# A change to a kernel

A Trainium2 kernel in raw Bass. Each change is traced through the code before it is run; then its result is given, and at the end why.

## The inputs

From the reference program:

~~~python
D_MODEL = 1024
BATCH = 1
SEQ = 512
DEPTH = 1
GRID_W = 64
HEAD_DIM = 64
ATTN_WIDTH = D_MODEL // 2
N_ATTN_HEADS = ATTN_WIDTH // HEAD_DIM
N_KV_HEADS = N_ATTN_HEADS // 4
KV_WIDTH = N_KV_HEADS * HEAD_DIM
SSM_WIDTH = D_MODEL // 2
SSM_HEAD_DIM = 64
SSM_HEADS = SSM_WIDTH // SSM_HEAD_DIM
SSM_GROUPS = 2
SSM_STATE = 128
SSM_CHUNK = 128
CONV_K = 5
XBC_WIDTH = SSM_WIDTH + 2 * SSM_GROUPS * SSM_STATE
D_MIX = ATTN_WIDTH + SSM_WIDTH
IN_SPLITS = (ATTN_WIDTH,
             ATTN_WIDTH + KV_WIDTH,
             ATTN_WIDTH + 2 * KV_WIDTH,
             ATTN_WIDTH + 2 * KV_WIDTH + SSM_WIDTH,
             ATTN_WIDTH + 2 * KV_WIDTH + SSM_WIDTH + XBC_WIDTH)
IN_WIDTH = IN_SPLITS[-1] + 2 * SSM_HEADS
Q_BLOCK = 128
ROPE_THETA = 10000.0
ROPE_AXIS_DIM = HEAD_DIM // 2
N_EXPERTS = 32
TOP_K = 4
D_EXPERT = D_MODEL
SWIGLU_LIMIT = 7.0
SWIGLU_ALPHA = 1.702
MOE_BLOCK = 128
EPS = 1e-6
kernel_name = "hymba_ssd_axial_gqa_moe_encoder"
_drawn_inputs = setup_inputs
def setup_inputs(seed: int = 0) -> dict:
    key = jax.random.key(seed)
    ks = jax.random.split(key, 24)
    f32 = jnp.float32
    nrm = lambda k, shape, s: jax.random.normal(k, shape, f32) * s
    gain = lambda k, shape: 1.0 + 0.02 * jax.random.normal(k, shape, f32)
    dt0 = jnp.exp(jax.random.uniform(ks[7], (DEPTH, 2, SSM_HEADS), f32) * (math.log(0.1) - math.log(0.001)) + math.log(0.001))
    return {
        "x": nrm(ks[0], (BATCH, SEQ, D_MODEL), 1.0),
        "norm_mix": gain(ks[1], (DEPTH, D_MODEL)),
        "w_in": nrm(ks[2], (DEPTH, D_MODEL, IN_WIDTH), D_MODEL ** -0.5),
        "q_norm": gain(ks[3], (DEPTH, HEAD_DIM)),
        "k_norm": gain(ks[4], (DEPTH, HEAD_DIM)),
        "conv_w": nrm(ks[5], (DEPTH, CONV_K, XBC_WIDTH), CONV_K ** -0.5),
        "conv_b": nrm(ks[6], (DEPTH, XBC_WIDTH), 0.02),
        "dt_bias": dt0 + jnp.log(-jnp.expm1(-dt0)),
        "a_log": jnp.log(jax.random.uniform(ks[8], (DEPTH, 2, SSM_HEADS), f32, 1.0, 16.0)),
        "d_skip": gain(ks[9], (DEPTH, SSM_HEADS)),
        "ssm_norm": gain(ks[10], (DEPTH, SSM_WIDTH)),
        "attn_norm": gain(ks[11], (DEPTH, ATTN_WIDTH)),
        "w_out": nrm(ks[12], (DEPTH, D_MIX, D_MODEL), D_MIX ** -0.5),
        "norm_ffn": gain(ks[13], (DEPTH, D_MODEL)),
        "w_router": nrm(ks[14], (DEPTH, D_MODEL, N_EXPERTS), D_MODEL ** -0.5),
        "b_router": nrm(ks[15], (DEPTH, N_EXPERTS), 0.01),
        "w_gate": nrm(ks[16], (DEPTH, N_EXPERTS, D_MODEL, D_EXPERT), D_MODEL ** -0.5),
        "b_gate": nrm(ks[17], (DEPTH, N_EXPERTS, D_EXPERT), 0.01),
        "w_up": nrm(ks[18], (DEPTH, N_EXPERTS, D_MODEL, D_EXPERT), D_MODEL ** -0.5),
        "b_up": nrm(ks[19], (DEPTH, N_EXPERTS, D_EXPERT), 0.01),
        "w_down": nrm(ks[20], (DEPTH, N_EXPERTS, D_EXPERT, D_MODEL), D_EXPERT ** -0.5),
        "b_down": nrm(ks[21], (DEPTH, N_EXPERTS, D_MODEL), 0.01),
    }
def setup_inputs(seed=0):
    import zlib
    import numpy as np
    out = dict(_drawn_inputs(seed))
    spreads = {}
    factors = {'d_skip': 13.317, 'b_router': 2.782, 'b_gate': 8.0, 'b_up': 24.381, 'b_down': 8.0}
    for name, (base, spread) in spreads.items():
        noise = np.random.default_rng([zlib.crc32(name.encode()), seed]).standard_normal(out[name].shape)
        drawn = base * np.exp(spread * noise) if base else spread * noise
        out[name] = __import__('jax').numpy.asarray(drawn.astype(out[name].dtype))
    for name, factor in factors.items():
        out[name] = (out[name] * factor).astype(out[name].dtype)
    return out
~~~

## The kernel

This version passes the check below. Parts that the changes do not touch are left out, as marked.

~~~python
import concourse.bass as bass
from concourse import mybir
from collections import namedtuple
from contextlib import ExitStack
import numpy as np
F32 = mybir.dt.float32
F32R = mybir.dt.float32r
I32 = mybir.dt.int32
U32 = mybir.dt.uint32
ALU = mybir.AluOpType
ACT = mybir.ActivationFunctionType
AX = mybir.AxisListType
P = 128
SEQ, DM = 512, 1024
NT = SEQ // P
KT = DM // P
HD = 64
NH, NKV = 8, 2
SH, SG, SN = 8, 2, 128
HPG = SH // SG
AW = NH * HD
KVW = NKV * HD
SW = SH * HD
GW = SW // SG
# ... lines 25 to 31 left out
NE, TOPK = 32, 4
# ... lines 33 to 36 left out
IW = 52
# ... lines 38 to 40 left out
SLOT = 4096
# ... lines 42 to 49 left out
FIXED = 2
# ... lines 51 to 71 left out
VISITS, AT = visits()
# ... lines 73 to 105 left out
            out += [(2, j - 1, r) for r in range(PIECES)]
    return out + [(2, NE - 1, r) for r in range(PIECES)]
TURNING = turning_uses()
# ... lines 109 to 115 stand in the diff
C_GM = C_REP + P
C_EPS = C_GM + MAX_GROUPS
C_ROW = C_EPS + 1
# ... lines 119 to 129 left out
def constants():
# ... lines 131 to 155 left out
    first = np.maximum(FIXED - row, 0) * f(1 << 15) - row
# ... lines 157 to 161 left out
def units():
# ... lines 163 to 165 left out
    u += ["q0", "kv0", "q1", "kv1"] + [f"cs{c}" for c in range(NT)] + ["tq0", "tk0"]
# ... lines 167 to 169 left out
    u += ["z1", "z2", "z3", "tq3", "tk3"]
    for c in range(NT):
        u += decay_units(c + 1) + [f"yd{c}"] + [f"sf{c}"] * (c < NT - 1) + [f"sb{c}"] * (c > 0)
# ... lines 173 to 202 stand in the diff
def hybrid_layer(nc, d, out, hn):
    ctx = ExitStack()
    with ctx:
        def sem(name):
            return ctx.enter_context(nc.semaphore(name))
        big = ctx.enter_context(nc.sbuf_tensor("ring", [P, 8 * SLOT], F32))
        ring, rows = big[:, 0:6 * SLOT], big[:, 6 * SLOT:8 * SLOT]
# ... lines 210 to 212 left out
        def take(n):
            at[0] += n
            assert at[0] <= REST, at[0]
            return rest[:, at[0] - n:at[0]]
        def cut(ap, *sizes):
            names = "abcd"[:len(sizes)]
            return ap.rearrange(f"p ({' '.join(names)}) -> p {' '.join(names)}", **dict(zip(names, sizes)))
        const = take(C_END)
        c_le, c_ge, c_gt, c_lt, ident, ones, iota = (const[:, n * P:(n + 1) * P] for n in range(7))
# ... lines 222 to 230 left out
        dtb, alog, dsk = take(2 * SH), take(2 * SH), take(SH)
# ... lines 232 to 235 left out
        pc_att, pc_ssm, pc_ffn = pcol[:, 56:60], pcol[:, 60:64], pcol[:, 64:72]
# ... lines 237 to 243 left out
        probs = [xsb_w[:, n * 512:n * 512 + 512] for n in range(4)]
# ... lines 245 to 252 left out
        posm = cut(vs_w[:, NT * NE * 2:NT * NE * 3], NT, NE)
# ... lines 254 to 258 left out
        xs = cut(xs_w, NT, SW)
# ... lines 260 to 262 left out
        xpad_w = take(2 * (SEQ + CONV - 1))
        xpad = cut(xpad_w, 2, SEQ + CONV - 1)
        ytmp = [xpad_w[:, n * 512:n * 512 + 512] for n in range(2)]
        QKW = (NH + NKV) * HD
        qk_w = take(3 * QKW + 2 * KVW)
        qk, qk2, qk3 = (qk_w[:, n * QKW:(n + 1) * QKW] for n in range(3))
# ... lines 269 to 275 stand in the diff
        mixsT = [cut(xc_w[:, n * 512:n * 512 + 512], SH // 2, P) for n in (4, 5)]
        ssq = take(NT); rstd = take(NT)
        dt_w = take(4 * NT * 16)
        dtr, dta, dtv, da = (cut(dt_w[:, n * NT * 16:(n + 1) * NT * 16], NT, 16) for n in range(4))
        ex = cut(take(NT * 48), NT, 48)
# ... lines 281 to 286 stand in the diff
        nmx = take(NT); ws = cut(take(NT * TOPK), NT, TOPK); wsum = take(NT); wrec = take(NT)
        items_f = cut(take(2 * IW), 2, IW)
        expert_i, over_i = take(NE), take(IW)
        over_n = take(1)
        idx_g = [take(1) for _ in range(2)]
        pay = [cut(take(NT * 2), NT, 2) for _ in range(2)]
        dmask = [cut(take(MAX_GROUPS * 2), MAX_GROUPS, 2) for _ in range(2)]
# ... lines 294 to 309 left out
        msk = cut(rt[:, 4, :], NT, NE)
# ... lines 311 to 316 left out
        x1 = cut(ring[:, SLOT:2 * SLOT], NT, DM)
# ... lines 318 to 320 left out
        ydsb = cut(ring[:, 2 * SLOT + 3072:2 * SLOT + 5120], NT, SW)
        w_out_s = cut(ring[:, 7 * 2048:9 * 2048], KT // 2, DM)
        ta = ring[:, 9 * 2048:10 * 2048]
        w_out_a = cut(ring[:, 10 * 2048:12 * 2048], KT // 2, DM)
        xn = cut(xc_w[:, 0:2 * DM], 2, DM)
        xd = [[w[:, n * 512:n * 512 + 512] for n in range(4)] for w in (ta, rows[:, 0:2048])]
        hrw = ta[:, 0:DM]
# ... lines 328 to 332 left out
        pair = [ctx.enter_context(nc.psum_tensor(f"pair{n}", [P, 1024], F32)) for n in range(4)]
        bank = [pair[n // 2][:, n % 2 * 512:n % 2 * 512 + 512] for n in range(8)]
# ... lines 335 to 340 left out
        def wait_full(eng, u):
            turn, b = where[u]
            eng.wait_ge(psum_full[b], turn + 1)
            return bank[b]
        def freed(ins, u):
            ins.then_inc(psum_free[where[u][1]], 1)
        def wait_taken(eng, u):
            turn, b = where[u]
            eng.wait_ge(psum_free[b], turn + 1)
# ... lines 350 to 352 left out
        s_woa, s_wos, s_wr, s_gffn = sem("w_out_attn_in"), sem("w_out_ssd_in"), sem("w_router_in"), sem("gain_ffn_in")
        s_xr = [sem(f"x{t}_again") for t in range(NT)]
        s_rstd, s_xn, s_pad0 = sem("rstd_ready"), sem("xn_ready"), sem("pads_zeroed")
        s_act, s_dve = sem("act_chain"), sem("dve_chain")
# ... lines 357 to 359 left out
        s_xdt, s_prev = sem("xdt_ready"), sem("prev_ready")
        s_qss, s_qrs, s_rot = sem("qk_copied"), sem("qk_rstd"), sem("qk_rotated")
        s_qsq = sem("qk_squares")
        s_zsig = sem("z_sigmoid")
        s_nb = sem("row_max")
        s_of, s_ofree = sem("attn_full"), sem("attn_taken")
# ... lines 366 to 372 stand in the diff
        s_wrg = sem("router_gained")
        s_key, s_prm, s_ovf = sem("keys_compared"), sem("order_columns"), sem("overflow_columns")
        s_tab, s_over, s_pay = sem("order_ready"), sem("overflow_ready"), sem("payload_ready")
# ... lines 376 to 392 left out
        hn_d = hn
# ... lines 394 to 396 left out
        def over(ap, k):
            return ap.unsqueeze(2).to_broadcast([P, ap.shape[1], k])
# ... lines 399 to 414 left out
        visit_at = [[visit(v) for v in vs_] for vs_ in AT]
# ... lines 416 to 490 left out
        def _(sp):
            def load(n, e):
                m, j, r = STREAM[n]
                turn, slot = at_piece[m, j, r]
                if turn:
                    piece_used(sp, n - NRING)
                sp.dma_start(pieces[slot], piece_source(m, e, r)).then_inc(s_raw[slot], 16)
            sp.dma_start(const, d["const"]).then_inc(s_const, 16)
            for t in range(NT):
                sp.dma_start(xsb[:, t, :], x_d[t]).then_inc(s_x[t], 16)
            for name, r0, n in (("norm_mix", 0, 8), ("conv_b", 8, 8), ("conv_w", 16, 40),
# ... lines 502 to 507 left out
                sp.dma_start(praw[r0:r0 + n, :], src).then_inc(s_par, 16)
            for n, (a, b) in enumerate(((XBC0, INW), (0, Z0), (Z0, XBC0))):
                sp.dma_start(w_in[:, :, a:b], w_in_d[:, :, a:b]).then_inc(s_win[n], 16)
                if n == 2:
                    sp.dma_start(w_out_a, w_out_d[:, 0:KT // 2, :]).then_inc(s_woa, 16)
                if n == 0:
                    for dst, src in ((dtb, d["dt_bias"][0].rearrange("a h -> (a h)")),
# ... lines 515 to 517 left out
                        sp.dma_start(dst, bc(src)).then_inc(s_rows, 16)
            wait_full(sp, f"z{NT - 1}")
            sp.dma_start(w_out_s, w_out_d[:, KT // 2:KT, :]).then_inc(s_wos, 16)
            for t in range(NT):
                sp.dma_start(x1[:, t, :], x_d[t]).then_inc(s_xr[t], 16)
            wait_full(sp, f"tk{NT - 1}")
            sp.dma_start(wr, d["w_router"][0].rearrange("(k p) n -> p k n", p=P)).then_inc(s_wr, 16)
            load(0, 0)
            load(1, 0)
            wait_full(sp, f"yd{NT - 1}")
            wait_full(sp, f"sb{NT - 1}")
            sp.dma_start(gffn, bc(d["norm_ffn"][0])).then_inc(s_gffn, 16)
            load(2, 0)
            load(3, 0)
            def store(t):
# ... lines 533 to 558 stand in the diff
            load(12, STREAM[12][1])
            store(NT - 1)
            for n in (13, 14):
                load(n, STREAM[n][1])
            sp.wait_ge(s_ost, 16 * NT)
            sp.wait_ge(s_hst, 16 * NT)
            wait_full(sp, f"lg{NT - 1}")
# ... lines 566 to 568 left out
            for n in range(NRING, len(STREAM)):
                m, j, r = STREAM[n]
                if j not in held:
                    if j == FIXED:
                        sp.wait_ge(s_tab, 1)
                    held[j] = position_expert(sp, j)
                load(n, held[j])
            sp.wait_ge(s_over, 1)
            def over_loads(q):
                sp.wait_ge(s_done, q + 1)
                e = over_expert(sp, q)
                for m in range(3):
                    src = d[BIASES[m]][0, e]
                    for k in range(NQ):
                        sp.dma_start(bias_x[k * TOK:(k + 1) * TOK, m * QW:(m + 1) * QW],
                                     bc(src[k * QW:(k + 1) * QW], TOK)).then_inc(s_bover, 16)
                for m in range(3):
                    for r in range(PIECES):
                        turn, slot = over_piece(q, m * PIECES + r)
                        sp.dma_start(pieces[slot], piece_source(m, e, r)).then_inc(s_raw[slot], 16)
# ... lines 589 to 594 stand in the diff
            for c in range(NT):
                for di, mask in enumerate((c_gt, c_lt)):
                    for g in range(SG):
# ... lines 598 to 601 left out
                            wait_full(pool, f"xT{NT - 1}b")
                        nc.gpsimd.tensor_tensor(
                            out=sm[k % 2], in0=times(mask, HPG),
# ... lines 605 to 623 stand in the diff
            nc.gpsimd.tensor_tensor(out=wr, in0=wr, in1=over(pc_ffn, NE), op=ALU.mult).then_inc(s_wrg, 1)
            wait_full(pool, f"yf{NT - 1}")
            wait_full(pool, f"os{NT - 1}b")
            nc.gpsimd.memset(xc_w[:, 2 * DM:4 * DM], 0.0).then_inc(s_zero, 1)
            pool.wait_ge(s_zero, 1)
            pool.wait_ge(s_of, NPAIR)
            p = nc.gpsimd
            p.tensor_copy(payload[:, :, :, 0], over(tok_c, NE)).then_inc(s_pay, 1)
            pool.wait_ge(s_hst, 16 * NT)
# ... lines 633 to 643 left out
            def scatter(vi):
# ... lines 645 to 648 left out
                for g in range(vi.G):
                    p.indirect_dma_start(
                        out=out_rows, out_offset=bass.IndirectOffsetOnAxis(ap=sidx[vi.ring][:, g:g + 1].bitcast(I32), axis=0),
                        in_=yrow_b[vi.b][:, g * QW:(g + 1) * QW], in_offset=None, bounds_check=SEQ * NQ - 1, oob_is_err=False,
                        compute_op=ALU.add).then_inc(s_scat, 16)
# ... lines 654 to 663 left out
            pool.wait_ge(s_ost, 16 * NT)
# ... lines 665 to 682 left out
        def _(act):
            chain = [0]
            def link(ins):
                chain[0] += 1
                ins.then_inc(s_act, 1)
                act.wait_ge(s_act, chain[0])
# ... lines 689 to 697 left out
            rms(rstd, ssq, DM).then_inc(s_rstd, 1)
# ... lines 699 to 723 left out
            def take_qkv(t):
# ... lines 725 to 732 left out
                nc.scalar.activation(qk2, qk, ACT.Square).then_inc(s_qsq, 1)
                act.wait_ge(s_qss, t + 2)
                rms(qrs, qss, HD).then_inc(s_qrs, 1)
# ... lines 736 to 773 left out
            for c in range(NT):
# ... lines 775 to 778 left out
                copy_out(f"yd{c}", ydsb[:, c, :])
            def weights(t):
                act.wait_ge(s_rt, t + 1)
# ... lines 782 to 794 stand in the diff
                        wait_full(act, f"p{s - 2}b")
                    for h in range(2):
                        ps = wait_full(act, f"s{s}{'ab'[h]}")
                        head = s % 4 * 2 + h
# ... lines 799 to 844 stand in the diff
                if back := before_turned(vi):
                    wait_unit(act, back.units[1])
                for h in range(2):
# ... lines 848 to 866 left out
            def weigh(vi):
                wait_unit_taken(act, vi.units[2])
                for g in range(vi.G):
                    y = yrow_b[vi.b][:, g * QW:(g + 1) * QW]
                    ins = nc.scalar.activation(y, y, ACT.Copy, scale=wv[vi.ring][:, g:g + 1])
                ins.then_inc(s_y, 1)
# ... lines 873 to 896 left out
        def _(dve):
            v = nc.vector
            chain = [0]
            def link(ins):
                chain[0] += 1
                ins.then_inc(s_dve, 1)
                dve.wait_ge(s_dve, chain[0])
            def tt(out, a, b, op=ALU.mult):
                return v.tensor_tensor(out=out, in0=a, in1=b, op=op)
            link(v.memset(xpad[:, :, 0:2], 0.0))
            v.memset(xpad[:, :, 2 + SEQ:4 + SEQ], 0.0).then_inc(s_pad0, 1)
            ps = wait_full(dve, "par")
            freed(v.tensor_copy(pcol, ps[:, 0:NPAR]), "par")
            wait_taken(dve, "par")
            for t in range(NT + 1):
                if t < NT:
# ... lines 913 to 915 left out
                    v.tensor_scalar(out=xn[:, t % 2, :], in0=xsb[:, t, :], scalar1=rstd[:, t:t + 1], scalar2=None,
                                    op0=ALU.mult).then_inc(s_xn, 1)
# ... lines 918 to 940 left out
            for n, ch in enumerate(CHANNELS):
# ... lines 942 to 945 left out
                for j in range(1, CONV):
                    ins = v.scalar_tensor_tensor(out=acc, in0=xpad[:, n % 2, j:j + SEQ],
# ... lines 948 to 957 left out
            def rotate(t):
                dve.wait_ge(s_qsq, t + 1)
                v.tensor_reduce(out=qss, in_=cut(qk2, 10, HD), axis=AX.X, op=ALU.add).then_inc(s_qss, 1)
# ... lines 961 to 966 left out
                for axis in range(2):
                    for x in range(2):
                        o = axis * 32 + x * 16
                        i_ = axis * 32 + (1 - x) * 16
                        ins = tt(cut(qk3, 10, HD)[:, :, o:o + 16], cut(qk, 10, HD)[:, :, i_:i_ + 16],
# ... lines 972 to 975 left out
                tt(qk3[:, 0:AW], qk3[:, 0:AW], qk2[:, 0:AW], ALU.add).then_inc(s_rot, 1)
            def by_head(ap):
                return cut(ap, SH, HD)
            seg = [0]
            def chunk(c):
# ... lines 981 to 996 left out
                tt(by_head(xwb), by_head(xdtb), over(ex[:, c, 24:32], HD)).then_inc(s_xdt, 1)
                wait_taken(dve, f"cb{c}")
                for di in range(2):
                    for g in range(SG):
                        k = seg[0]
                        wait_taken(dve, f"sg{c}{'fb'[di]}{g}")
                        if c >= 2 and k % 4 == 0:
                            wait_full(dve, f"yd{c - 2}")
                        tt(gdec[c % 2][k % 4], eseg[k % 2], times(cbm[:, di, g * P:(g + 1) * P], HPG)).then_inc(s_g, 1)
# ... lines 1006 to 1030 left out
            def carry_back():
                link(tt(by_head(ytmp[0]), by_head(prevb[2]), over(ex[:, 2, 40:48], HD)))
                link(tt(prevb[1], prevb[1], ytmp[0], ALU.add))
                link(tt(by_head(ytmp[0]), by_head(prevb[1]), over(ex[:, 1, 40:48], HD)))
# ... lines 1035 to 1049 stand in the diff
                else:
                    wait_full(dve, f"tk{NT - 1}")
                tt(mixs[i % 2], ytmp[0], zs[:, i, :]).then_inc(s_ys, 1)
            def choose(t):
                link(v.tensor_copy(ixf[:, t, :], ix8[:, t, :].bitcast(U32)))
                link(tt(chosen[:, t, :, :], times(iota[:, 0:NE], TOPK), over(ixf[:, t, 0:TOPK], NE), ALU.is_equal))
                v.tensor_reduce(out=msk[:, t, :], in_=chosen[:, t, :, :].rearrange("p k e -> p e k"), axis=AX.X,
                                op=ALU.add).then_inc(s_cnt, 1)
            def weigh(t):
                dve.wait_ge(s_rte, t + 1)
                link(v.reciprocal(wrec[:, t:t + 1], wsum[:, t:t + 1]))
                link(v.tensor_scalar(out=ws[:, t, :], in0=ws[:, t, :], scalar1=wrec[:, t:t + 1], scalar2=None,
                                     op0=ALU.mult))
                link(tt(weighed[:, t, :, :], chosen[:, t, :, :], over(ws[:, t, :], NE)))
                link(v.tensor_reduce(out=payload[:, t, :, 1], in_=weighed[:, t, :, :].rearrange("p k e -> p e k"),
                                     axis=AX.X, op=ALU.add))
            def place(out, before_, mask):
                return v.scalar_tensor_tensor(out=out, in0=cut(before_, out.shape[1], NE), scalar=1.0, in1=mask,
                                              op0=ALU.add, op1=ALU.mult)
            def onehot_tiles(vi, e, tiles):
                c = vi.G * TOK
                buf = cut((onehot_x if vi.off else onehot)[:, 0:NT * c], NT, c)
# ... lines 1072 to 1084 stand in the diff
                    for h in range(2):
                        ps = wait_full(dve, f"s{s}{'ab'[h]}")
                        ins = v.reduce_max(nb[s % 2][:, h:h + 1], ps[:, :], AX.X)
# ... lines 1088 to 1163 stand in the diff
                    wait_taken(dve, f"lg{t}")
                    link(v.max(m8[:, t, :], lg[:, t, :]))
# ... lines 1166 to 1171 stand in the diff
            freed(place(posm[:, NT - 1:NT, :], ps[:, 0:NE], msk[:, NT - 1:NT, :]), "cum")
            wait_taken(dve, "cum")
            def onehots(vi, e, tiles=range(NT)):
# ... lines 1175 to 1179 left out
            def index(vi):
# ... lines 1181 to 1184 left out
                v.tensor_scalar(out=idx_g[vi.b][0:c, :].bitcast(I32), in0=ps[0:c, 0:1], scalar1=FAR, scalar2=None,
                                op0=ALU.add).then_inc(s_idx, 1)
                v.tensor_tensor(out=dmask[vi.b][0:c, 0:vi.G, :],
                                in0=ps[0:c, 0:2].unsqueeze(1).to_broadcast([c, vi.G, 2]),
                                in1=gm_c[0:c, 0:vi.G].unsqueeze(2).to_broadcast([c, vi.G, 2]),
                                op=ALU.mult).then_inc(s_tfree[use[1]], 1)
# ... lines 1191 to 1200 left out
            def plus_bias(vi, dst, m):
                turn, n = vi.units[m]
                ps = wait_unit(dve, vi.units[m])
                tt(by_group(dst, vi), by_group(ps, vi), times(bias_x[:, m * QW:(m + 1) * QW], vi.G),
                   ALU.add).then_inc(s_ufree[n], 1)
# ... lines 1206 to 1216 left out
            def up(vi, lk):
# ... lines 1218 to 1224 left out
                v.scalar_tensor_tensor(out=ub[:, 0:w], in0=ub[:, 0:w], scalar=1.0, in1=sg_rows(vi)[:, 0:w], op0=ALU.add,
                                       op1=ALU.mult).then_inc(s_act_, 1)
# ... lines 1227 to 1282 left out
            for n in range(2):
                ins = v.tensor_scalar(out=rhs2[:, n, :], in0=ident[:, 0:IW], scalar1=icol[:, 2 + n:3 + n], scalar2=None,
# ... lines 1285 to 1346 left out
        def _(pe):
            T = nc.tensor
            def begin(u):
                turn, b = where[u]
                if turn:
                    pe.wait_ge(psum_free[b], turn)
                return bank[b]
            def end(ins, u):
                ins.then_inc(psum_full[where[u][1]], 1)
            def transposes(u, ins_):
                ps = begin(u)
                for n, a in enumerate(ins_):
                    k = a.shape[0]
                    last = T.transpose(ps[:, n * P:n * P + k], a, ident[0:k, 0:k])
                end(last, u)
# ... lines 1362 to 1448 left out
            for c in range(NT):
                decays(c + 1)
                wait_taken(pe, f"tb{c}")
                pe.wait_ge(s_xdt, c + 1)
# ... lines 1453 to 1468 left out
            def attend(p):
                i, j = divmod(p, 4)
                if i and j == 0:
                    pe.wait_ge(s_ofree, i)
                for h in range(2):
                    wait_taken(pe, f"p{p}{'ab'[h]}")
                kv = 2 * j // (NH // NKV)
                for kt in range(NT):
                    for h in range(2):
                        last = T.matmul(bank[7][h * HD:(h + 1) * HD, j * P:(j + 1) * P], vs[:, kt, kv * HD:(kv + 1) * HD],
                                        probsT[p % 2 * 2 + h][:, kt, :], start=(kt == 0), stop=(kt == NT - 1))
                last.then_inc(s_of, 1)
            def out_half(u, src, w, h, between=None):
                ps = begin(u)
                for k in range(KT // 2):
                    if between and k in between:
                        between[k]()
                    last = T.matmul(ps[:, :], src[:, k, :], w[:, k, h * 512:h * 512 + 512],
                                    start=(k == 0), stop=(k == KT // 2 - 1))
                end(last, u)
            def attn_squares(t):
                pe.wait_ge(s_sq, t + 1)
# ... lines 1491 to 1504 left out
            for s in range(STEPS):
                if s < NPAIR:
                    i, j = divmod(s, 4)
                    pss = [begin(f"s{s}{h}") for h in "ab"]
                    for h in range(2):
# ... lines 1510 to 1535 stand in the diff
                            ps = begin(f"{name}{c}")
                            for g in range(SG):
# ... lines 1538 to 1567 stand in the diff
                    for k in range(KT):
                        if k == KT // 2:
                            wait_taken(pe, f"th{t}b")
                        last = T.matmul(ps[:, 0:NE], hrT[:, k, :], wr[:, k, :], start=(k == 0), stop=(k == KT - 1))
                    end(last, f"lg{t}")
# ... lines 1573 to 1576 left out
            def turned(ins, use):
                ins.then_inc(s_tfull[use[1]], 1)
# ... lines 1579 to 1723 left out
def kernel(**inputs):
# ... lines 1725 to 1734 left out
    hn = nc.dram_tensor("normed_rows", (SEQ, DM), F32, kind="Internal").ap()
# ... lines 1736 to 1738 left out
~~~

## The check

Each version is built for the chip and then run in the instruction-level simulator with its race detector on. The run must end, and the outputs must be finite and agree with the reference within bounds. A version can fail by a data race, a semaphore race, a deadlock, NaN or inf, wrong values, a read of memory that it has not written, or a refusal by the build. The simulator fills memory that was never written with NaN and refuses most reads of bytes that still belong to an earlier tile.

## Change 1, to the kernel above

~~~diff
--- before.py
+++ after.py
@@ -109,7 +109,7 @@
 UNITS = product_units()
 STREAM = weight_stream()
 SETS = 3
-RING_AT = (0, 1, 12, 13, 16, 4, 5, 6, 7, 8, 2, 14, 15, 10, 11, 3, 9)
+RING_AT = (0, 1, 12, 13, 16, 4, 5, 6, 2, 7, 8, 14, 15, 10, 11, 3, 9)
 OVER_USES = [("d", 0), ("r", 0), ("x", 0), ("x", 1), ("a", 0), ("a", 1)]
 C_LE, C_GE, C_GT, C_LT, C_ID, C_ONE, C_IOTA = (n * P for n in range(7))
 C_REP = 7 * P
@@ -173,30 +173,31 @@
     for s in range(STEPS):
         if s < NPAIR:
             u += [f"s{s}a", f"s{s}b"]
-        if 1 <= s <= NPAIR:
-            u += [f"p{s - 1}a", f"p{s - 1}b"]
-        if turn_at(s, RS, 4) is not None:
-            u += [f"rs{turn_at(s, RS, 4)}"]
-        if turn_at(s, TS, 2) is not None:
-            u += [f"ts{turn_at(s, TS, 2)}"]
-        if turn_at(s, YO, 2) is not None:
-            i = turn_at(s, YO, 2)
+        if 0 <= s - PT < NPAIR:
+            u += [f"p{s - PT}a", f"p{s - PT}b"]
+        if (i := turn_at(s, RS, 4)) is not None:
+            u += [f"rs{i}"]
+        if (i := turn_at(s, TS, 3)) is not None:
+            u += [f"ts{i}"]
+        if (i := turn_at(s, YO, 3)) is not None:
             u += [f"yf{i}"] * (i > 0) + [f"yb{i}"] * (i < NT - 1)
-        if turn_at(s, OS, 2) is not None:
-            u += [f"os{turn_at(s, OS, 2)}{h}" for h in "ab"]
-        for first, names in ((OP, ("an{}", "op{}a", "op{}b", "th{}a")), (TH, ("th{}b",)), (LG, ("lg{}",))):
-            if turn_at(s, first, 4) is not None:
-                t = turn_at(s, first, 4)
-                for name in names:
-                    u += ["cue"] * (name == "op{}b" and t == NT - 1) + [name.format(t)]
+        if (i := turn_at(s, OS, 3)) is not None:
+            u += [f"os{i}{h}" for h in "ab"]
+        if (t := turn_at(s, OP, 4)) is not None:
+            u += [f"an{t}", f"op{t}a"] + ["cue"] * (t == NT - 1) + [f"op{t}b"]
+        if (t := turn_at(s, TH, 4)) is not None:
+            u += [f"th{t}a", f"th{t}b"]
+        if (t := turn_at(s, LG, 4)) is not None:
+            u += [f"lg{t}"]
     return u + ["cum", "cnt", "cnc", "rnk", "prm"]
 def decay_units(c):
     return [f"cb{c}"] + [f"sg{c}{d}{g}" for d in "fb" for g in range(SG)] if c < NT else []
 CHANNELS = (6, 7, 4, 5, 0, 1, 2, 3)
 NPAIR = NT * NH // 2
-YO, TS, OS = 1, 3, 5
-RS, OP, TH, LG = 5, 6, 7, 8
-STEPS = LG + 4 * (NT - 1) + 1
+PT, PV = 2, 3
+YO, TS, OS = 1, 4, 6
+RS, OP, TH, LG = 5, 8, 9, 10
+STEPS = LG + 4 * (NT - 1) + 2
 def turn_at(s, first, every):
     t, r = divmod(s - first, every)
     return t if r == 0 and 0 <= t < NT else None
@@ -269,7 +270,7 @@
         dtT = qk2[:, 0:SEQ]
         kd = cut(qk_w[:, 3 * QKW:], NKV, 2, HD)
         mixs = [qk_w[:, n * 512:n * 512 + 512] for n in range(2)]
-        junk = qk_w[:, 1024:1536]
+        junk, rsq = qk_w[:, 1024:1280], qk_w[:, 1280:1792]
         wr = cut(qk_w[:, 3 * QKW:], KT, NE)
         mixaT = [cut(xc_w[:, n * 512:n * 512 + 512], NH // 2, P) for n in range(2)]
         rsT, sqT = (xc_w[:, n * 512:n * 512 + 512] for n in (2, 3))
@@ -281,6 +282,7 @@
         qss = take(10); qrs = take(10)
         nb = [take(2) for _ in range(2)]
         sums = cut(take(2 * NH), 2, NH)
+        rsum = take(NH)
         nss = cut(take(3 * 8), 3, 8); nrs = cut(take(3 * 8), 3, 8)
         lg = cut(take(NT * NE), NT, NE)
         m8 = cut(take(NT * 8), NT, 8); ix8 = cut(take(NT * 8), NT, 8); ixf = cut(take(NT * 8), NT, 8)
@@ -366,7 +368,7 @@
         s_ys, s_yn = sem("ssd_rows"), sem("ssd_rstd")
         s_an, s_sq = sem("attn_rstd"), sem("attn_squares")
         s_rs, s_mixs = sem("sums_inverted"), sem("mix_ssd")
-        s_skip, s_y0, s_zg, s_wog = sem("skip_scaled"), sem("skip_added"), sem("z_gated"), sem("w_out_gained")
+        s_zg, s_wog = sem("z_gated"), sem("w_out_gained")
         s_x1n, s_h = sem("x1_rstd"), sem("h_ready")
         s_hst, s_ost = sem("h_stored"), sem("x1_stored")
         s_rt, s_rte, s_cnt = sem("logit_max"), sem("weights_exp"), sem("mask_ready")
@@ -533,26 +535,20 @@
                 wait_taken(sp, f"op{t}a")
                 wait_taken(sp, f"op{t}b")
                 sp.dma_start(out_d[t * P:(t + 1) * P, :], x1[:, t, :]).then_inc(s_ost, 16)
-            def store_normed(t):
-                sp.wait_ge(s_h, t + 1)
-                sp.dma_start(hn_d[t * P:(t + 1) * P, :], hrw).then_inc(s_hst, 16)
             store(0)
-            store_normed(0)
-            sp.wait_ge(s_y0, NT)
-            load(4, 0)
             sp.wait_ge(s_ys, NT)
             wait_full(sp, f"yf{NT - 1}")
-            for n in (5, 6, 7):
-                load(n, 0)
+            for n in (4, 5, 6, 7):
+                load(n, STREAM[n][1])
             store(1)
-            store_normed(1)
+            sp.wait_ge(s_h, 2)
+            wait_full(sp, "th1b")
+            sp.wait_ge(s_ost, 16 * 2)
+            load(8, STREAM[8][1])
             wait_full(sp, f"os{NT - 1}b")
-            for n in (8, 9):
+            for n in (9, 10):
                 load(n, STREAM[n][1])
-            sp.wait_ge(s_ost, 16 * 2)
-            load(10, STREAM[10][1])
             store(2)
-            store_normed(2)
             wait_full(sp, f"p{NPAIR - 1}b")
             load(11, STREAM[11][1])
             sp.wait_ge(s_of, NPAIR)
@@ -589,6 +585,12 @@
             overflow(sp, over_loads)
         @block.gpsimd
         def _(pool):
+            wait_taken(pool, "par")
+            pool.wait_ge(s_woa, 16)
+            wait_full(pool, "kv0")
+            for n in range(KT // 2):
+                nc.gpsimd.tensor_tensor(out=w_out_a[:, n, :], in0=w_out_a[:, n, :],
+                                        in1=pc_att[:, n:n + 1].to_broadcast([P, DM]), op=ALU.mult).then_inc(s_wog, 1)
             k = 0
             pool.wait_ge(s_da, 1)
             pool.wait_ge(s_const, 16)
@@ -605,19 +607,7 @@
                             in1=over(da[:, c, di * SH + g * HPG:di * SH + (g + 1) * HPG], P),
                             op=ALU.mult).then_inc(s_sm, 1)
                         k += 1
-            wait_taken(pool, "par")
-            pool.wait_ge(s_woa, 16)
-            for n in range(KT // 2):
-                nc.gpsimd.tensor_tensor(out=w_out_a[:, n, :], in0=w_out_a[:, n, :],
-                                        in1=pc_att[:, n:n + 1].to_broadcast([P, DM]), op=ALU.mult).then_inc(s_wog, 1)
-            pool.wait_ge(s_xdt, NT)
             for c in range(NT):
-                nc.gpsimd.tensor_tensor(out=cut(xs[:, c, :], SH, HD), in0=cut(xs[:, c, :], SH, HD), in1=over(dsk, HD),
-                                        op=ALU.mult).then_inc(s_skip, 1)
-            for c in range(NT):
-                wait_taken(pool, f"yd{c}")
-                pool.wait_ge(s_skip, c + 1)
-                nc.gpsimd.tensor_tensor(out=ydsb[:, c, :], in0=ydsb[:, c, :], in1=xs[:, c, :], op=ALU.add).then_inc(s_y0, 1)
                 pool.wait_ge(s_zsig, c + 1)
                 nc.gpsimd.tensor_tensor(out=zs[:, c, :], in0=zs[:, c, :], in1=xc[:, c, :], op=ALU.mult).then_inc(s_zg, 1)
             pool.wait_ge(s_wr, 16)
@@ -782,13 +772,10 @@
                 nc.scalar.activation(ws[:, t, :], m8[:, t, 0:TOPK], ACT.Exp, bias=nmx[:, t:t + 1],
                                      accum_out=wsum[:, t:t + 1]).then_inc(s_rte, 1)
             nc.scalar.preload_act_table_set(LN_AND_EXP)
+            def store_normed(t):
+                act.wait_ge(s_h, t + 1)
+                act.dma_start(hn_d[t * P:(t + 1) * P, :], hrw).then_inc(s_hst, 16)
             for s in range(STEPS):
-                if turn_at(s, OP, 4) is not None:
-                    i = turn_at(s, OP, 4)
-                    act.wait_ge(s_ofree, i + 1)
-                    if i:
-                        wait_full(act, f"an{i - 1}")
-                    nc.scalar.activation(sqT, mixaT[i % 2].rearrange("p a b -> p (a b)"), ACT.Square).then_inc(s_sq, 1)
                 if s < NPAIR:
                     act.wait_ge(s_nb, s + 1)
                     if s >= 2:
@@ -799,46 +786,45 @@
                         freed(nc.scalar.activation(probs[s % 2 * 2 + h], ps[:, :], ACT.Exp, scale=HD ** -0.5,
                                                    bias=nb[s % 2][:, h:h + 1],
                                                    accum_out=sums[:, s // 4 % 2, head:head + 1]), f"s{s}{'ab'[h]}")
-                if 1 <= s <= NPAIR:
-                    n = s - 1
+                if 0 <= s - PT < NPAIR:
+                    n = s - PT
                     if n >= 2:
                         act.wait_ge(s_of, n - 1)
                     ps = wait_full(act, f"p{n}a")
                     freed(nc.scalar.activation(probsT[n % 2 * 2], cut(ps[:, :], NT, P), ACT.Copy), f"p{n}a")
-                if turn_at(s, RS, 4) is not None:
-                    i = turn_at(s, RS, 4)
+                if (i := turn_at(s, RS, 4)) is not None:
                     if i:
                         act.wait_ge(s_ofree, i)
                     copy_out(f"rs{i}", rsT)
-                if turn_at(s, YO + 1, 2) is not None:
-                    i = turn_at(s, YO + 1, 2)
+                if (i := turn_at(s, RS + 2, 4)) is not None:
+                    act.wait_ge(s_ofree, i + 1)
+                    nc.scalar.activation(sqT, mixaT[i % 2].rearrange("p a b -> p (a b)"), ACT.Square).then_inc(s_sq, 1)
+                if (i := turn_at(s, YO + 2, 3)) is not None:
                     act.wait_ge(s_ys, i + 1)
                     for g in range(SG):
                         col = i * SG + g
-                        link(nc.scalar.activation(junk[:, 0:GW], mixs[i % 2][:, g * GW:(g + 1) * GW], ACT.Square,
+                        link(nc.scalar.activation(junk, mixs[i % 2][:, g * GW:(g + 1) * GW], ACT.Square,
                                                   accum_out=nss[:, 1, col:col + 1]))
                     rms(nrs[:, 1, i * SG:(i + 1) * SG], nss[:, 1, i * SG:(i + 1) * SG], GW).then_inc(s_yn, 1)
-                if turn_at(s, OP, 4) is not None:
-                    t = turn_at(s, OP, 4)
+                if (t := turn_at(s, OP, 4)) is not None:
                     ps = wait_full(act, f"an{t}")
                     freed(nc.scalar.activation(nrs[:, 0, t:t + 1], ps[:, 0:1], ACT.Ln, scale=1.0 / AW, bias=eps_c), f"an{t}")
                     wait_taken(act, f"an{t}")
                     nc.scalar.activation(nrs[:, 0, t:t + 1], nrs[:, 0, t:t + 1], ACT.Exp, scale=-0.5).then_inc(s_an, 1)
-                    if t == NT - 1:
-                        for c in range(t):
-                            weights(c)
+                if (t := turn_at(s, TH, 4)) is not None:
                     if t:
                         wait_full(act, f"lg{t - 1}")
                         act.wait_ge(s_hst, 16 * t)
                     else:
                         wait_full(act, f"sb{NT - 1}")
                     copy_out(f"th{t}a", hrT[:, 0:4, :])
-                    wait_taken(act, f"op{t}a")
                     wait_taken(act, f"op{t}b")
                     link(nc.scalar.activation(hrw, x1[:, t, :], ACT.Square, accum_out=nss[:, 2, t:t + 1]))
                     rms(nrs[:, 2, t:t + 1], nss[:, 2, t:t + 1], DM).then_inc(s_x1n, 1)
-            act.wait_ge(s_h, NT)
-            act.dma_start(hn_d[(NT - 1) * P:NT * P, :], hrw).then_inc(s_hst, 16)
+                if (t := turn_at(s, LG + 1, 4)) is not None:
+                    store_normed(t)
+                    if t < NT - 1:
+                        weights(t)
             weights(NT - 1)
             def take_rows(vi):
                 c = vi.G * TOK
@@ -1035,15 +1021,15 @@
                 tt(prevb[0], prevb[0], ytmp[0], ALU.add).then_inc(s_prev, 1)
                 dve.wait_ge(s_prev, 1)
             def combine(i):
-                dve.wait_ge(s_y0, i + 1)
-                total = ydsb[:, i, :]
+                wait_taken(dve, f"yd{i}")
+                link(tt(by_head(ytmp[0]), by_head(xs[:, i, :]), over(dsk, HD)))
+                link(tt(ytmp[0], ytmp[0], ydsb[:, i, :], ALU.add))
                 for name, col, has in (("yf", 0, i > 0), ("yb", 8, i < NT - 1)):
                     if has:
                         ps = wait_full(dve, f"{name}{i}")
                         freed(tt(by_head(ytmp[1]), by_head(ps[:, :]), over(ex[:, i, col:col + 8], HD)), f"{name}{i}")
                         wait_taken(dve, f"{name}{i}")
-                        link(tt(ytmp[0], total, ytmp[1], ALU.add))
-                        total = ytmp[0]
+                        link(tt(ytmp[0], ytmp[0], ytmp[1], ALU.add))
                 dve.wait_ge(s_zg, i + 1)
                 if i >= 2:
                     wait_full(dve, f"ts{i - 2}")
@@ -1072,13 +1058,46 @@
                 for t in tiles:
                     v.tensor_scalar(out=buf[:, t, :], in0=iota[:, 0:c], scalar1=vi.off + 1.0,
                                     scalar2=posm[:, t, bass.ds(e, 1)], op0=ALU.add, op1=ALU.is_equal)
+            def add_rows(u, t, scaled):
+                for h in range(2):
+                    ps = wait_full(dve, f"{u}{t}{'ab'[h]}")
+                    part = x1[:, t, h * 512:h * 512 + 512]
+                    if scaled:
+                        wait_taken(dve, f"os{t}{'ab'[h]}")
+                        ins = v.scalar_tensor_tensor(out=part, in0=ps[:, :], scalar=nrs[:, 0, t:t + 1], in1=part,
+                                                     op0=ALU.mult, op1=ALU.add)
+                    else:
+                        ins = tt(part, ps[:, :], part, ALU.add)
+                    freed(ins, f"{u}{t}{'ab'[h]}")
             for s in range(STEPS):
-                if turn_at(s, TS + 1, 2) is not None:
-                    i = turn_at(s, TS + 1, 2)
+                if (i := turn_at(s, RS + 2, 4)) is not None:
+                    wait_taken(dve, f"rs{i}")
+                    dve.wait_ge(s_of, 4 * i + 4)
+                    if i >= 2:
+                        wait_full(dve, f"op{i - 2}b")
+                    tt(mixaT[i % 2], cut(bank[7][:, :], NH // 2, P), cut(rsT, NH // 2, P)).then_inc(s_ofree, 1)
+                if (i := turn_at(s, TS, 3)) is not None:
+                    dve.wait_ge(s_yn, i + 1)
+                    tt(cut(mixs[i % 2], SG, GW), cut(mixs[i % 2], SG, GW), over(nrs[:, 1, i * SG:(i + 1) * SG], GW)
+                       ).then_inc(s_mixs, 1)
+                if (i := turn_at(s, TS + 1, 3)) is not None:
                     ps = wait_full(dve, f"ts{i}")
                     if i >= 2:
                         wait_full(dve, f"os{i - 2}b")
                     freed(tt(mixsT[i % 2], cut(ps[:, :], 4, P), over(pc_ssm, P)), f"ts{i}")
+                if (t := turn_at(s, OS + 1, 3)) is not None:
+                    dve.wait_ge(s_xr[t], 16)
+                    add_rows("os", t, False)
+                if (t := turn_at(s, OP + 1, 4)) is not None:
+                    if t == NT - 1:
+                        for c in range(t):
+                            weigh(c)
+                        ps = wait_full(dve, "cue")
+                        freed(place(posm[:, 0:t, :], ps[:, 0:t * NE], msk[:, 0:t, :]), "cue")
+                        wait_taken(dve, "cue")
+                        onehot_tiles(visit_at[0][0], 0, range(t))
+                    dve.wait_ge(s_an, t + 1)
+                    add_rows("op", t, True)
                 if s < NPAIR:
                     if s >= 2:
                         wait_taken(dve, f"s{s - 2}b")
@@ -1088,76 +1107,35 @@
                     link(ins)
                     v.tensor_scalar(out=nb[s % 2], in0=nb[s % 2], scalar1=-HD ** -0.5, scalar2=None,
                                     op0=ALU.mult).then_inc(s_nb, 1)
-                if 1 <= s <= NPAIR:
-                    n = s - 1
+                if s == 0:
+                    carry_back()
+                if 0 <= s - PT < NPAIR:
+                    n = s - PT
                     if n >= 2:
                         dve.wait_ge(s_of, n - 1)
                     ps = wait_full(dve, f"p{n}b")
                     freed(v.tensor_copy(probsT[n % 2 * 2 + 1], cut(ps[:, :], NT, P)), f"p{n}b")
-                if s == 0:
-                    carry_back()
-                if turn_at(s, RS - 1, 4) is not None:
-                    i = turn_at(s, RS - 1, 4)
+                if (i := turn_at(s, RS - 1, 4)) is not None:
                     wait_taken(dve, f"s{4 * i + 3}b")
                     if i:
-                        wait_full(dve, f"an{i - 1}")
+                        wait_full(dve, f"rs{i - 1}")
                     else:
                         dve.wait_ge(s_zg, NT)
-                    v.reciprocal(by_head(sqT), over(sums[:, i % 2, :], HD)).then_inc(s_rs, 1)
-                if s == LG + 4 * (NT - 2) + 1:
-                    for c in range(NT - 1):
-                        choose(c)
-                if turn_at(s, RS, 4) is not None:
-                    i = turn_at(s, RS, 4)
-                    wait_taken(dve, f"rs{i}")
-                    dve.wait_ge(s_of, 4 * i + 4)
-                    if i >= 2:
-                        wait_full(dve, f"op{i - 2}b")
-                    tt(mixaT[i % 2], cut(bank[7][:, :], NH // 2, P), cut(rsT, NH // 2, P)).then_inc(s_ofree, 1)
-                if turn_at(s, TS, 2) is not None:
-                    i = turn_at(s, TS, 2)
-                    dve.wait_ge(s_yn, i + 1)
-                    tt(cut(mixs[i % 2], SG, GW), cut(mixs[i % 2], SG, GW), over(nrs[:, 1, i * SG:(i + 1) * SG], GW)
-                       ).then_inc(s_mixs, 1)
-                if turn_at(s, YO, 2) is not None:
-                    combine(turn_at(s, YO, 2))
-                if turn_at(s, OS, 2) is not None:
-                    t = turn_at(s, OS, 2)
-                    dve.wait_ge(s_xr[t], 16)
-                    for h in range(2):
-                        u = f"os{t}{'ab'[h]}"
-                        ps = wait_full(dve, u)
-                        part = x1[:, t, h * 512:h * 512 + 512]
-                        freed(tt(part, ps[:, :], part, ALU.add), u)
-                if turn_at(s, OP, 4) is not None:
-                    t = turn_at(s, OP, 4)
-                    if t == NT - 1:
-                        ps = wait_full(dve, "cue")
-                        freed(place(posm[:, 0:t, :], ps[:, 0:t * NE], msk[:, 0:t, :]), "cue")
-                        wait_taken(dve, "cue")
-                        onehot_tiles(visit_at[0][0], 0, range(t))
-                    dve.wait_ge(s_an, t + 1)
-                    for h in range(2):
-                        wait_taken(dve, f"os{t}{'ab'[h]}")
-                        u = f"op{t}{'ab'[h]}"
-                        ps = wait_full(dve, u)
-                        part = x1[:, t, h * 512:h * 512 + 512]
-                        freed(v.scalar_tensor_tensor(out=part, in0=ps[:, :], scalar=nrs[:, 0, t:t + 1], in1=part,
-                                                     op0=ALU.mult, op1=ALU.add), u)
-                if turn_at(s, TH, 4) is not None:
-                    t = turn_at(s, TH, 4)
+                    link(v.reciprocal(rsum, sums[:, i % 2, :]))
+                    v.tensor_copy(by_head(rsq), over(rsum, HD)).then_inc(s_rs, 1)
+                if (i := turn_at(s, YO + 1, 3)) is not None:
+                    combine(i)
+                if (t := turn_at(s, LG, 4)) is not None:
                     ps = wait_full(dve, f"th{t}b")
+                    if t:
+                        wait_full(dve, f"lg{t - 1}")
                     freed(v.tensor_copy(hrT[:, 4:8, :], cut(ps[:, :], 4, P)), f"th{t}b")
                     dve.wait_ge(s_x1n, t + 1)
                     if t == 0:
                         dve.wait_ge(s_gffn, 16)
                     v.scalar_tensor_tensor(out=hrw, in0=x1[:, t, :], scalar=nrs[:, 2, t:t + 1], in1=gffn,
                                            op0=ALU.mult, op1=ALU.mult).then_inc(s_h, 1)
-                if turn_at(s, LG, 4) is not None:
-                    t = turn_at(s, LG, 4)
-                    if t == NT - 1:
-                        for c in range(t):
-                            weigh(c)
+                if (t := turn_at(s, LG + 1, 4)) is not None:
                     ps = wait_full(dve, f"lg{t}")
                     freed(v.scalar_tensor_tensor(out=lg[:, t, :], in0=ps[:, 0:NE], scalar=nrs[:, 2, t:t + 1], in1=brow,
                                                  op0=ALU.mult, op1=ALU.add), f"lg{t}")
@@ -1166,6 +1144,11 @@
                     v.tensor_scalar(out=nmx[:, t:t + 1], in0=m8[:, t, 0:1], scalar1=-1.0, scalar2=None,
                                     op0=ALU.mult).then_inc(s_rt, 1)
                     link(v.max_index(ix8[:, t, :].bitcast(U32), m8[:, t, :], lg[:, t, :]))
+                if s == NPAIR + 1:
+                    choose(0)
+                    choose(1)
+                if s == LG + 1 + 4 * (NT - 2):
+                    choose(NT - 2)
             choose(NT - 1)
             weigh(NT - 1)
             ps = wait_full(dve, "cum")
@@ -1510,26 +1493,20 @@
                         r = slice(h * HD, (h + 1) * HD)
                         end(T.matmul(pss[h][:, :], qT[r, j, i * P:(i + 1) * P], kT[r, 2 * j // (NH // NKV), :],
                                      start=True, stop=True), f"s{s}{'ab'[h]}")
-                if 1 <= s <= NPAIR:
+                if 0 <= s - PT < NPAIR:
+                    n = s - PT
                     for h in range(2):
-                        wait_taken(pe, f"s{s - 1}{'ab'[h]}")
-                        transposes(f"p{s - 1}{'ab'[h]}",
-                                   [probs[(s - 1) % 2 * 2 + h][:, n * P:(n + 1) * P] for n in range(NT)])
-                if turn_at(s, RS, 4) is not None:
-                    i = turn_at(s, RS, 4)
+                        wait_taken(pe, f"s{n}{'ab'[h]}")
+                        transposes(f"p{n}{'ab'[h]}", [probs[n % 2 * 2 + h][:, k * P:(k + 1) * P] for k in range(NT)])
+                if (i := turn_at(s, RS, 4)) is not None:
                     pe.wait_ge(s_rs, i + 1)
-                    ps = begin(f"rs{i}")
-                    for n in range(NH // 2):
-                        last = T.transpose(ps[:, n * P:(n + 1) * P], sqT[:, n * P:(n + 1) * P], ident)
-                    end(last, f"rs{i}")
-                if 2 <= s <= NPAIR + 1:
-                    attend(s - 2)
-                if turn_at(s, TS, 2) is not None:
-                    i = turn_at(s, TS, 2)
+                    transposes(f"rs{i}", [rsq[:, n * P:(n + 1) * P] for n in range(NH // 2)])
+                if 0 <= s - PV < NPAIR:
+                    attend(s - PV)
+                if (i := turn_at(s, TS, 3)) is not None:
                     pe.wait_ge(s_mixs, i + 1)
                     transposes(f"ts{i}", [mixs[i % 2][:, n * P:(n + 1) * P] for n in range(4)])
-                if turn_at(s, YO, 2) is not None:
-                    c = turn_at(s, YO, 2)
+                if (c := turn_at(s, YO, 3)) is not None:
                     pe.wait_ge(s_prev, 1)
                     for name, prev, has in (("yf", prevf, c > 0), ("yb", prevb, c < NT - 1)):
                         if has:
@@ -1538,30 +1515,24 @@
                                 last = T.matmul(ps[:, g * GW:(g + 1) * GW], xc[:, 6 + g, c * P:(c + 1) * P],
                                                 prev[c][:, g * GW:(g + 1) * GW], start=True, stop=True)
                             end(last, f"{name}{c}")
-                if turn_at(s, OS, 2) is not None:
-                    t = turn_at(s, OS, 2)
+                if (t := turn_at(s, OS, 3)) is not None:
                     wait_taken(pe, f"ts{t}")
                     pe.wait_ge(s_wos, 16)
                     for h in range(2):
                         out_half(f"os{t}{'ab'[h]}", mixsT[t % 2], w_out_s, h)
-                if turn_at(s, OP, 4) is not None:
-                    t = turn_at(s, OP, 4)
+                if (t := turn_at(s, OP, 4)) is not None:
                     pe.wait_ge(s_ofree, t + 1)
                     pe.wait_ge(s_wog, KT // 2)
                     begin(f"an{t}")
                     out_half(f"op{t}a", mixaT[t % 2], w_out_a, 0, {2: lambda: attn_squares(t)})
                     if t == NT - 1:
                         before_last_tile()
-                    def first_rows():
-                        wait_taken(pe, f"op{t}a")
-                        transposes(f"th{t}a", [x1[:, t, n * P:(n + 1) * P] for n in range(4)])
-                    out_half(f"op{t}b", mixaT[t % 2], w_out_a, 1, {3: first_rows})
-                if turn_at(s, TH, 4) is not None:
-                    t = turn_at(s, TH, 4)
-                    wait_taken(pe, f"op{t}b")
-                    transposes(f"th{t}b", [x1[:, t, n * P:(n + 1) * P] for n in range(4, 8)])
-                if turn_at(s, LG, 4) is not None:
-                    t = turn_at(s, LG, 4)
+                    out_half(f"op{t}b", mixaT[t % 2], w_out_a, 1)
+                if (t := turn_at(s, TH, 4)) is not None:
+                    for h in range(2):
+                        wait_taken(pe, f"op{t}{'ab'[h]}")
+                        transposes(f"th{t}{'ab'[h]}", [x1[:, t, n * P:(n + 1) * P] for n in range(4 * h, 4 * h + 4)])
+                if (t := turn_at(s, LG, 4)) is not None:
                     wait_taken(pe, f"th{t}a")
                     pe.wait_ge(s_wrg, 1)
                     ps = begin(f"lg{t}")
~~~

### Trace

1. Hunks in order.
- `RING_AT`: load 8 goes to piece 2, loads 9 and 10 to pieces 7 and 8.
- `units()` and constants: scores at s, transposes at s-2 (`PT`), attend at s-3 (`PV`). YO 1,4,7,10; TS 4,7,10,13; OS 6,9,12,15; RS 5,9,13,17; OP 8,12,16,20; TH 9,13,17,21; LG 10,14,18,22; STEPS 24.
- `junk` is `qk_w` 1024:1280, `rsq` 1280:1792; new `rsum`.
- `s_skip` and `s_y0` are removed.
- SP: loads reordered, normed-row stores removed.
- Pool: `w_out_a` gain moved first, skip and add removed.
- ACT: normed-row stores and `weights` moved, squares at RS+2.
- DVE: `combine` does the skip; consumers mostly move one step later.
- PE: matching order, `th` halves together.

2. Does PE's order of units equal `units()`? At s=9 the list gives s9a,b, p7a,b, rs1, os1a,b, th0a,b; PE begins the scores, p7, rs1, (attend 6, bank 7), os1, th0. At s=20: an3, op3a, cue, op3b; PE runs `begin(an)`, op a, `before_last_tile()`, op b. At s=10: p8, ts2, yf3, lg0 on both sides. The orders agree.

3. Can a bank's former holder be freed only by something later? The allocation lines are left out; rotation over seven banks is tried as a likely case.
- Step 7: yf2 and yb2 take os0a and os0b, freed at the head of DVE step 7, before its scores. That needs `s_yn` 2 (ACT 6, after combine(1) in DVE 5).
- Step 8: an0, op0a, op0b take ts1 (DVE 8 head), yf2, yb2 (combine(2), DVE 8). combine(2) asks for ts0 full, from PE 4, and nothing of op0.
- Step 9: rs1 takes an0 (ACT 8), os1 takes op0 (DVE 9 head, after `s_an` 1), th0 takes s9 (ACT 9).
- Step 10: p8b takes os1a (DVE 10 head); lg0 takes th0b, freed in DVE 10 `LG`, reached once p8b is full.
- Step 12: s12b takes yf3 (DVE 11), p10a takes lg0 (DVE 11).
- Step 17: p15 takes os3, freed in DVE 16. Step 20: op3b takes rs3, freed in ACT 17.
No cycle appears.

4. Semaphore cycles of attention. attend(4) at PE 7 waits `s_ofree` 1. DVE step 7 gives it first, after rs0 taken (ACT 5) and `s_of` 4 (attend(3), PE 6). probsT at n waits `s_of` n-1, from PE step n+1, before DVE step n+2. ACT exp at s waits `p{s-2}b` full, which PE issues at step s after the scores and without needing exp s. The last attend(15) is at s=18, inside the loop, and DVE 19 waits for it. This closes.

5. `sums` and `rsum`. The reciprocal for i runs at DVE 4i+4 after `s{4i+3}b` is taken. ACT rewrites slot 0 at s=8, after `s_nb` 9, which follows DVE 4's linked reciprocal. Shapes are [P,8] and [P,8,64]. `link` separates reciprocal and copy, which matters because the Trainium skill's Vector engine page says a same-engine read after write is not made safe by the drain. Heads 2n,2n+1 fill block n, as bank 7's rows and columns expect.

6. Does `rsq` collide? It lies in old `qk3`, read by tq3, which PE issues before tk3. The first write is DVE 4; combine(0) at DVE 2 has already passed `wait_full(dve, f"tk{NT - 1}")`. Later writes wait `rs{i-1}` full. `mixs` ends at 1024, `junk` at 1280, `wr` starts at 1920. The ranges are disjoint.

7. Was a guard lost on `sqT`? The old code waited `an{i-1}` full before the square. Now square i runs at ACT 4i+7, while ACT 4i+4 already waited `an{i-1}` full in its OP block, so the guard survives in ACT's order. `rsT` waits `s_ofree` i. `mixaT[i % 2]` waits `op{i-2}b` full, whose squares waited `s_sq`. The first overwrite of the z columns in `xc_w` follows `dve.wait_ge(s_zg, NT)` at DVE 4.

8. `combine`. ydsb is read after `wait_taken yd{i}`. xs was read by chunks on DVE. `dsk` was formerly reached by Pool through `s_xdt`, a DVE increment, which suggests the row loads were already ordered before DVE's chunks; the wait line is left out. The two new tensor ops are linked. carry_back ends with `dve.wait_ge(s_prev, 1)` before ytmp[0] is reused. combine(3) runs at DVE 11; mixs[1] waits ts1 full (PE 7).

9. SP loads. Piece 16 plausibly holds xs (its old guard was `s_y0`); load 4 now waits `s_ys` 4, after every read in combine. Piece 2 is words 4096:6144, x1 tiles 0 and 1. Its readers are the stores (`s_ost` 32), transposes (`th1b`), ACT square and DVE row (`s_h` 2). Pieces 7 and 8 are `w_out_s`, guarded by os3b full. Pieces 10 and 11 are still loaded after store(3). Loads 4 to 7 use `STREAM[n][1]`; the old constant 0 fits position 0.

10. hrw and `s_hst`. ACT stores row t at 11,15,19,23, after `s_h` t+1. The square that overwrites hrw at 13,17,21 waits 16t, and DVE's write waits that square's rms. All four DMAs are on one queue, each complete before the next is issued, so no partial increments mix. The DMA page's warning about two DMAs sharing a semaphore does not apply. hrT's second half now waits `lg{t-1}` full.

11. Routing. weights(0..2) at ACT 11,15,19 wait `s_rt`, set in the same DVE step, which needs nothing later of ACT. choose(0),(1) are at DVE 17, choose(2) at 19, weigh at 21, cue at PE 20. The weights precede weigh. The placement of `rt`, `chosen` and `weighed` is left out. If `chosen` lay in `rsq`'s words, DVE 17 would race with rs3; nothing printed puts it there. posm in `vs_w` is written at DVE 21, after `s_of` 16.

12. Pool prologue. It waits kv0 full before producing `s_sm`. If sg0 preceded kv0 on PE, that would hang. The printed list has q0, kv0, q1, kv1 and then cs; decay unit 0 stands in hidden lines, plausibly later since its `da` is needed. The gain needs par and `s_woa`, both waited. Moving the zs product ahead loses only waits for xs and ydsb, which Pool no longer touches. The Pool memset of `xc_w` 2048:4096 still waits yf3 and os3b.

13. Forecast. No certain fault was found. The riskiest new access is `rsq` written by DVE while PE transposes it, closed by `wait_full(dve, f"rs{i - 1}")`. The remaining doubt is an overlay in unseen lines, which would show as a race, and the kv0 wait. The version is expected to pass.

Verdict before the run: it passes the check (chance of passing: 77 in 100).

### Result

The version passed the check. It also gave the right result on a Trainium2 chip.

## Why change 1 passed

A near version failed with a data race:

~~~text
RaceCondition: Single-core race (core 0)
READ(ring) without proper synchronization with prior op WRITE(ring) which is DVE instruction #294, but this READ is only synchronized with DVE instructions through #293.
[cut]
~~~

From that version to this one:

~~~diff
--- before.py
+++ after.py
@@ -819,4 +819,5 @@
                         wait_full(act, f"sb{NT - 1}")
                     copy_out(f"th{t}a", hrT[:, 0:4, :])
+                    wait_taken(act, f"op{t}b")
                     link(nc.scalar.activation(hrw, x1[:, t, :], ACT.Square, accum_out=nss[:, 2, t:t + 1]))
                     rms(nrs[:, 2, t:t + 1], nss[:, 2, t:t + 1], DM).then_inc(s_x1n, 1)
~~~

The easiest place to break is ACT's `TH` block. `nc.scalar.activation(hrw, x1[:, t, :], ACT.Square, ...)` reads all 1024 columns of an x1 tile. DVE's `add_rows("op", t, True)` writes them in two halves, each signalled by its own `freed`.

`copy_out(f"th{t}a", ...)` waits for PE's first group of transposes, which PE issues after `wait_taken(pe, f"op{t}a")`. That orders ACT behind columns 0:512, so the old explicit `op{t}a` wait could go. PE's explicit `op{t}b` wait stands only before `th{t}b`, and ACT never waits for `th{t}b`. For t = 0 and 1 (steps 9 and 13) ACT's `act.wait_ge(s_nb, s + 1)` also orders it behind both halves, because DVE raises `s_nb` after `add_rows` in the same step. For t = 2 and 3 (steps 17 and 21) no scores are left, and columns 512:1024 are covered only by `wait_taken(act, f"op{t}b")`.

The near version lacked that one line. Its message reports a READ of `ring`, where x1 lies, ordered through DVE #293 but not behind the WRITE #294. The added wait stands directly before the Square, so the pair is the Square and the second-half `scalar_tensor_tensor`. That #293 is the first half is inferred, since the message does not name the instructions. The deciding rule comes from the code and the message: a wait on one half's increment does not cover the next DVE instruction.

Several of DVE's later consumers were moved one step, but this wait holds by semaphore and not by step. The chip effect of the missing line was not run.

The trace in hindsight. The forecast was right. Steps 3, 4 and 10 carried it: bank reuse, attention waits, and the order of hrw and its stores. The place the near version broke was never tested. Step 10 follows the Square only as a writer of hrw, step 9 only as a reader to finish before load 8, and neither asks whether both halves of x1 were written before it; the dropped `op{t}a` wait was not listed either. Steps 3, 8, 9, 11 and 12 rested partly on left-out lines: bank rotation, the `dsk` load wait, xs in piece 16, the place of `chosen`, and kv0 before the first `sg`. The pass shows no race or hang from these in the simulator, and the chip run gave the right result.

To carry over. When a change drops or moves waits around a tile that another engine writes in halves, check for each full-width reader that some wait, direct or through a third engine, covers the last half and not only the first.
